# A change to a kernel

A Trainium2 kernel in raw Bass. Each change is traced through the code before it is run; then its result is given, and at the end why.

## The inputs

From the reference program:

~~~python
D_MODEL = 1024
BATCH = 1
SEQ = 512
DEPTH = 1
DEC_BATCH = 1
DEC_SEQ = 32
PAST_LEN = 512
CHUNK = 64
LEFT_CHUNKS = 8
BAND_LEFT = LEFT_CHUNKS * CHUNK
BAND = BAND_LEFT + CHUNK
N_HEADS_A = 8
HEAD_DIM_A = 64
D_ATTN = N_HEADS_A * HEAD_DIM_A
REL_CLIP = 128
N_REL = REL_CLIP + CHUNK
N_HEADS_B = 8
HEAD_DIM_B = 64
D_RWKV = N_HEADS_B * HEAD_DIM_B
DECAY_RANK = 64
ICLR_RANK = 64
GATE_RANK = 128
SHIFT_COLS = 3 * D_RWKV + DECAY_RANK + ICLR_RANK + GATE_RANK
N_BRANCH = 2
PROJ_COLS = 3 * D_ATTN + SHIFT_COLS + N_BRANCH * D_MODEL
D_FF = -(-8 * D_MODEL // (3 * 256)) * 256
RMS_EPS = 1e-6
GN_EPS = 64e-5
NEG_INF = -1e30
kernel_name = 'chunk_hybrid_stream_step'
_drawn_inputs = setup_inputs
def setup_inputs(seed: int = 0) -> dict:
    key = jax.random.key(seed)
    ks = iter(jax.random.split(key, 40))
    nrm = lambda shape, s: jax.random.normal(next(ks), shape, jnp.float32) * s
    W = min(BAND_LEFT, PAST_LEN)
    return {
        'x_prompt': nrm((BATCH, SEQ, D_MODEL), 1.0),
        'x_sample': nrm((DEC_BATCH, DEC_SEQ, D_MODEL), 1.0),
        'cache_attn_k': nrm((DEPTH, DEC_BATCH, W, N_HEADS_A, HEAD_DIM_A), 1.0),
        'cache_attn_v': nrm((DEPTH, DEC_BATCH, W, N_HEADS_A, HEAD_DIM_A), 1.0),
        'state_wkv': nrm((DEPTH, DEC_BATCH, N_HEADS_B, HEAD_DIM_B, HEAD_DIM_B), 0.5),
        'state_shift': nrm((DEPTH, DEC_BATCH, SHIFT_COLS), 1.0),
        'c_prompt': nrm((BATCH, D_MODEL), 1.0),
        'c_sample': nrm((DEC_BATCH, D_MODEL), 1.0),
        'w_ada': nrm((DEPTH, D_MODEL, 6 * D_MODEL), 0.5 * D_MODEL ** -0.5),
        'b_ada': nrm((DEPTH, 6 * D_MODEL), 0.02),
        'g_norm': 1.0 + nrm((DEPTH, 2, D_MODEL), 0.05),
        'w_in': nrm((DEPTH, D_MODEL, PROJ_COLS), D_MODEL ** -0.5),
        'rel_bias': nrm((DEPTH, N_HEADS_A, N_REL), 0.5),
        'mu': jax.random.uniform(next(ks), (DEPTH, SHIFT_COLS), jnp.float32),
        'w0': nrm((DEPTH, D_RWKV), 0.5),
        'w_decay_up': nrm((DEPTH, DECAY_RANK, D_RWKV), 0.5 * DECAY_RANK ** -0.5),
        'a0': nrm((DEPTH, D_RWKV), 0.5),
        'w_iclr_up': nrm((DEPTH, ICLR_RANK, D_RWKV), 0.5 * ICLR_RANK ** -0.5),
        'w_rg_up': nrm((DEPTH, GATE_RANK, D_RWKV), GATE_RANK ** -0.5),
        'k_k': 0.85 + nrm((DEPTH, D_RWKV), 0.1),
        'k_a': 1.0 + nrm((DEPTH, D_RWKV), 0.1),
        'r_k': nrm((DEPTH, N_HEADS_B, HEAD_DIM_B), 0.1),
        'gn_g': 1.0 + nrm((DEPTH, D_RWKV), 0.05),
        'gn_b': nrm((DEPTH, D_RWKV), 0.02),
        'w_out_attn': nrm((DEPTH, D_ATTN, D_MODEL), D_ATTN ** -0.5),
        'w_out_rwkv': nrm((DEPTH, D_RWKV, D_MODEL), D_RWKV ** -0.5),
        'w_out': nrm((DEPTH, D_MODEL, D_MODEL), D_MODEL ** -0.5),
        'w_ffn_in': nrm((DEPTH, D_MODEL, 2 * D_FF), D_MODEL ** -0.5),
        'w_ffn_out': nrm((DEPTH, D_FF, D_MODEL), D_FF ** -0.5),
        'g_final': 1.0 + nrm((D_MODEL,), 0.05),
    }
def setup_inputs(seed=0):
    import zlib
    import numpy as np
    out = dict(_drawn_inputs(seed))
    spreads = {}
    factors = {'cache_attn_k': 5.523,
     'cache_attn_v': 4.749,
     'state_wkv': 2.713,
     'state_shift': 3.541,
     'rel_bias': 5.99,
     'gn_g': 8.0,
     'gn_b': 41.46}
    for name, (base, spread) in spreads.items():
        noise = np.random.default_rng([zlib.crc32(name.encode()), seed]).standard_normal(out[name].shape)
        drawn = base * np.exp(spread * noise) if base else spread * noise
        out[name] = __import__('jax').numpy.asarray(drawn.astype(out[name].dtype))
    for name, factor in factors.items():
        out[name] = (out[name] * factor).astype(out[name].dtype)
    return out
~~~

## The kernel

This version passes the check below. Parts that the changes do not touch are left out, as marked.

~~~python
from contextlib import ExitStack, contextmanager
import concourse.bass as bass
from concourse import mybir
F32 = mybir.dt.float32
F32R = mybir.dt.float32r
ACT = mybir.ActivationFunctionType
ALU = mybir.AluOpType
AX = mybir.AxisListType.X
P = 128
KAPPA = 0.6065306597126334
RMS_EPS, GN_EPS, KK_MIN, NEG = 1e-6, 64e-5, 1e-24, -1e30
class Chain:
# ... lines 13 to 20 left out
        before = self.base + self.n
# ... lines 22 to 26 left out
def build(nc, x_prompt, x_sample, cache_k, cache_v, state_wkv, state_shift, c_prompt, c_sample, w_ada, b_ada,
# ... lines 28 to 33 left out
    L = 64
# ... lines 35 to 39 left out
    NH, DH = 8, 64
# ... lines 41 to 55 left out
    PERS, HH, HL, XT, RAW, HI, LO, ZS, E = 16512, 20224, 37760, 55296, 72832, 89216, 105600, 121984, 152736
    ADDR_EARLY = (HH, HH + 8192, HH + 16384, HH + 24576, ZS, ZS + 8192, ZS + 16384, E + 61440)
    ADDR_LATE = (E + 61440, XT, XT + 8192)
# ... lines 59 to 61 left out
    with ctx:
        def sem(name):
            return ctx.enter_context(nc.semaphore(name))
        at = lambda name, shape, offset, dt=F32: nc.alloc_sbuf_tensor_at(name, shape, dt, offset=offset)
# ... lines 66 to 68 left out
        ident, anti, ones = [at(n, [P, P], PERS + 512 * i) for i, n in enumerate(("ident", "anti", "ones"))]
# ... lines 70 to 80 left out
        xT = at("xT", [P, KD, W], XT)
        x_hi, x_lo = at("x_hi", [P, UC], XT, F32R), at("x_lo", [P, UC], XT + 8192, F32R)
# ... lines 83 to 94 left out
        strictU, inclU, sU32, iU32 = [at(n, [P, L], E + 71488 + 256 * i) for i, n in enumerate(
# ... lines 96 to 105 left out
        ada_w = [at(f"ada_w{k}", [P, UC], a) for k, a in enumerate(ADDR_EARLY)]
        ada_l = [at(f"ada_l{q}", [P, UC], a) for q, a in enumerate(ADDR_LATE)]
# ... lines 108 to 118 left out
        def made(q):
# ... lines 120 to 123 left out
            yield from row((HI, HL)[q], (
                ("ATs", 2, L), ("BDs", 4, L), ("CTs", 2, L), ("XX", 4, L), ("Pb", 2, L), ("KC", 2, P)))
            yield from row((LO, HL + 4608)[q], (("WU", 2, P), ("tk", 3, P)))
        ATs, BDs, CTs, XX, Pb, KC, WU, tk = zip(made(0), made(1))
        X, XT = [x[:, 0:2] for x in XX], [x[:, 2:4] for x in XX]
        SLOT1 = [a + 8192 + 2208 * i for a in (HI, LO, RAW) for i in range(3)]
        sets = [[at(f"{n}{q}", [P, W + (n == "E1")], a) for n, a in zip(("kt", "bh", "kh", "bl", "kl", "rt", "E1"), places)]
                for q, places in enumerate((SLOT1[0:7], [HH + 2208 * i for i in range(7)]))]
# ... lines 132 to 135 left out
        four = [at(n, [P, HP, TS], HL + 13312 + 512 * i) for i, n in enumerate(
# ... lines 137 to 175 left out
        ps = ctx.enter_context(nc.psum_tensor("ps", [P, 8, 512], F32))
# ... lines 177 to 223 left out
        sc_mm, at_ev, tk_ev, masked, cv_mm, cv_ev, x0_done = [sem(n) for n in (
            "sc_mm", "at_ev", "tk_ev", "masked", "cv_mm", "cv_ev", "x0_done")]
# ... lines 226 to 228 left out
        lev_x = [sem(f"lev_x{q}") for q in range(2)]
# ... lines 230 to 258 left out
        U_OB = U_OA + NO
        U_WO = U_OB + NO
        U_UP = U_WO + NWO
        U_DN = U_UP + NUP
        KDN = FT // 2
        U_ST, NST = U_UP + 1, NUP - 1
        NPR, NPL, NSM = 7, 3, 4
        PRODUCT_BANK = (0, 2, 0, 3, 0, 3, 0)
        SUM_BANK = {2: 4, 3: 5, 4: 6, 6: 7}
        PLAIN, SUMMED = (0, 1, 5), (2, 4, 3, 6)
        NLATE = (NSEC - 1) * KD
        NFLIP = NSEC + 1
        def late_upto(u):
            return max(0, min(NLATE, -(-NLATE * (u - 1) // 10)))
        T_QKV = 1
        T_MG = T_QKV + 2 * U_MG
        T_OA = T_MG + 2 * NG
        T_OB = T_OA + KD
        T_WO = T_OB + KD
        T_UP = T_WO + 2 * NWO
        T_DN = T_UP
        T_Y = T_DN + KD
        M_OA = U_OA
        M_OB = M_OA + 3 * NO
        M_WO = M_OB + 3 * NO
        M_UP = M_WO + NWO
        TILES = [(t * P, P) for t in range(TT)] + [(S0, TS)]
        BACK = list(range(2 * KD))
        NT, NR_ = HP * TT, 2 * HP
        part = [slice(0, DH), slice(DH, P)]
        def n_levels(n):
            return 5 if n < NT else 4
        def lev_at(n, lev):
            return 5 * (n // 2) + lev
        def bank(q, i):
# ... lines 294 to 299 stand in the diff
            b = (5, 3, 4, 0)[hp]
            return ps[:, b, 256:256 + DH], ps[:, b, 256 + DH:256 + 2 * DH]
        def operands(n):
            if n == NT:
                return [x[:, :, :].rearrange("p a c -> p (a c)") for x in four]
            hp, t = divmod(n, TT)
            c = slice(t * P, (t + 1) * P)
            q = hp % 2
            return [x[:, c] for x in (kt[q], bh[q], kh[q], rt[q], bl[q], kl[q])] + [zs[:, 2 * HP + hp, 1 + t * P:1 + (t + 1) * P]]
        A_S = (0, 6, 12, 18, 25)
        A_PV = (5, 11, 17, 24, 30)
        def head_at(p, after, late=0):
            for t, s in enumerate(A_S):
                for e in range(2):
                    if p == s + after + e + (late if t == 3 else 0):
                        return t, e
            return None
        def scored(t):
            return TILES[t][1], (t + 1) * P if t < TT else T + TS
        def prelude(eng, link, hp, k):
            q = hp % 2
            z = lambda i: zs[:, hp + i * HP, 1:W + 1]
            p1 = lambda c: par[:, c:c + 1]
            k_hp, a_hp, e1 = kk[:, hp, :], aa[:, hp, :], E1[q]
            tt, sts = eng.tensor_tensor, eng.tensor_scalar
            def at_ends(dst, src):
                ends = e1[:, L:T + 1:L].unsqueeze(2).to_broadcast([P, NCH, L])
                ch = lambda x: x[:, 0:T].rearrange("p (c l) -> p c l", l=L)
                tt(ch(dst), ch(src), ends, ALU.mult)
                return tt(dst[:, S0:W], src[:, S0:W], e1[:, W:W + 1].to_broadcast([P, TS]), ALU.mult)
            if k == 0:
                link(sts(kh[q][:, :], a_hp, p1(KAc + hp), omka[:, hp:hp + 1], ALU.mult, ALU.add))
            if k == 1:
                link(tt(kh[q][:, :], kh[q][:, :], z(1), ALU.mult))
            if k == 2:
# ... lines 335 to 369 left out
        def _(sp):
# ... lines 371 to 373 left out
            def columns(w, col, s):
                sp.dma_start(slot(s, 0, 4), w8(w)[:, 0:4, bass.ds(col, UW)]).then_inc(raw_in[s], 16)
                sp.dma_start(slot(s, 4, 8), w8(w)[:, 4:8, bass.ds(col, UW)]).then_inc(raw_in[s], 16)
# ... lines 377 to 477 left out
            def up(i, s):
                sp.wait_ge(lo_done, i - 1)
                for b in range(2):
                    sp.dma_start(slot(s, 0, 8)[:, :, b * P:b * P + P],
                                 w8(w_ffn_in)[:, :, bass.ds(i * P + (b * FF - U_UP * P), P)]).then_inc(raw_in[s], 16)
            def up_blocks(i, s):
                for m, b in enumerate((1, 0)):
                    sp.dma_start(w_raw[:, s, m * KD * P:(m + 1) * KD * P].rearrange("p (k m) -> p k m", k=KD),
                                 w8(w_ffn_in)[:, :, bass.ds(i * P + (b * FF - U_UP * P), P)]).then_inc(raw_in[s], 16)
# ... lines 487 to 497 left out
            def down_load(m, j):
                s = (U_DN + j) % 2
                for a, b in ((0, KDN // 2), (KDN // 2, KDN)):
                    sp.dma_start(dn(s, a, b), wd[:, j * KDN + a:j * KDN + b, bass.ds(m * P, P)])\
# ... lines 502 to 510 left out
            for t, (_, rows) in enumerate(TILES):
# ... lines 512 to 522 left out
        def _(pool):
# ... lines 524 to 532 left out
            def low(i, s, cols=UC):
# ... lines 534 to 536 left out
                pool.tensor_tensor(w_lo[:, s, 0:cols], w_raw[:, s, 0:cols], w_hi[:, s, 0:cols].bitcast(F32),
                                   ALU.subtract).then_inc(lo_done, 1)
            def low_in_four(i, s):
                pool.wait_ge(hi_done, i + 1)
                pool.wait_ge(unit_mm, i - 1)
                for b in range(0, UC, UC // 4):
                    ins = pool.tensor_tensor(w_lo[:, s, b:b + UC // 4], w_raw[:, s, b:b + UC // 4],
                                             w_hi[:, s, b:b + UC // 4].bitcast(F32), ALU.subtract)
# ... lines 545 to 552 left out
            def keep(m):
                for c in range(2):
                    i = pool.tensor_copy(m[part[c], :], full[part[c], c * L:(c + 1) * L])
# ... lines 556 to 613 left out
            def attn_low(hp):
                pool.wait_ge(oah_done, hp + 1)
                pool.tensor_tensor(oal[:, hp, :], oaT[:, hp, :], oah[:, hp, :].bitcast(F32), ALU.subtract)\
# ... lines 617 to 656 left out
            pool.tensor_tensor(x_lo[:, :], w_raw[:, (U_OB + 1) % 2, :], x_hi[:, :].bitcast(F32), ALU.subtract)\
                .then_inc(lo_done, 1)
            def token_low(c):
                pool.wait_ge(th_done, TH + c + 1)
                for b in range(0, 4, 2):
                    ins = pool.tensor_tensor(tl[:, b:b + 2, c, :], tq[:, c % 2, b:b + 2, :], th[:, b:b + 2, c, :].bitcast(F32),
                                             ALU.subtract)
# ... lines 664 to 669 left out
            def blocks_low(i, s):
                for p in PLAIN:
# ... lines 672 to 674 left out
                    pool.tensor_tensor(slot_of(ws_lo, p), block_source(s, p), slot_of(ws_hi, p).bitcast(F32), ALU.subtract)                        .then_inc(wslo_done, 1)
            two_by_two(pool, U_ST, NST, blocks_low)
            def down_low(i, s):
                pool.wait_ge(hi_done, i + (1 - NST))
                pool.wait_ge(unit_mm, i - (1 + NST))
                pool.tensor_tensor(w_lo[:, 1 - s, 0:KDN * P], w_raw[:, s, 0:KDN * P],
                                   w_hi[:, 1 - s, 0:KDN * P].bitcast(F32), ALU.subtract).then_inc(lo_done, 1)
            two_by_two(pool, U_DN + 2, NDN - 2, down_low)
        @block.scalar
        def _(act):
# ... lines 685 to 698 left out
            for t, (_, rows_) in enumerate(TILES):
# ... lines 700 to 712 left out
            def high(i, s, cols=UC):
# ... lines 714 to 716 left out
                act.activation(w_hi[:, s, 0:cols], w_raw[:, s, 0:cols], ACT.Copy).then_inc(hi_done, 1)
# ... lines 718 to 720 left out
            for k in range(KD):
                act.activation(hh[:, k, 0:H], xn[:, k, 0:H], ACT.Copy, scale=gsc[:, 0, k, 0:1]).then_inc(hh_done, 1)
            high(1, 1)
            act.wait_ge(xd_free, 4)
            for k in range(KD):
                act.activation(hh[:, k, H:S0], xn[:, k, H:S0], ACT.Copy, scale=gsc[:, 0, k, 0:1])
                act.activation(hh[:, k, S0:W], xn[:, k, S0:W], ACT.Copy, scale=gsc[:, 0, k, 1:2]).then_inc(hh_done, 1)
# ... lines 728 to 730 left out
            act.activation(hh[:, :, T:T + 2], mod[:, SH1:SH1 + KD, :], ACT.Copy).then_inc(hh_done, 1)
            act.wait_ge(ext_made, 1)
            act.dma_start(ext_d, rbx[:, 0:EXT]).then_inc(ext_out, 16)
            def projected(n, q, dst, done, count, func=ACT.Identity, scale=1.0):
# ... lines 735 to 738 left out
                act.activation(c, ps[:, b, T - H:T - H + 2], ACT.Copy, scale=scale).then_inc(sh_ev, 1)
# ... lines 740 to 754 left out
            def k_store(t):
# ... lines 756 to 759 left out
                act.activation(ktok[0:rows_, t % 2, :], ps[0:rows_, 4, :], ACT.Copy).then_inc(ktok_ev, 1)
# ... lines 761 to 763 left out
            for i in range(U_MG):
# ... lines 765 to 771 left out
                if i == 1:
                    act.wait_ge(ext_out, 16)
                    act.dma_start(skew_d, bass.AP(tensor=ext_d.tensor, offset=0, ap=[[0, P], [EXT, NH], [1, EXT]]))\
                       .then_inc(skew_out, 16)
                if i == 4:
                    act.wait_ge(skew_out, 16)
                    act.dma_start(bias[:, :, :], bass.AP(tensor=skew_d.tensor, offset=P - 1,
# ... lines 779 to 803 left out
            for g in range(NG):
# ... lines 805 to 819 left out
                    act.wait_ge(kkv, 1)
                    act.activation(ss8[:, :], ss8[:, :], ACT.Sqrt).then_inc(rkk, 1)
                for m in range(2):
                    if g:
                        act.wait_ge(g_out[m], 16 * g + 16)
                    projected(2 * i + m, m, gst[:, m, :], (tile_mm, unit_mm)[m], i + 1, ACT.Sigmoid)
                    if m == 0 and 1 <= g <= HP:
                        act.wait_ge(gate_mm, g)
                        if g >= 2:
                            act.wait_ge(rg_out, RG_OUT + 16 * (g - 1))
                        act.activation(halves(rg_sb[:, :]), pair(3), ACT.Copy).then_inc(rg_ev, 1)
                        act.wait_ge(rg_ev, RG_EV + g)
                        act.dma_start(g_d[2 * KD + g - 1], rg_sb[:, :]).then_inc(rg_out, 16)
                if g == NG - 2:
                    act.wait_ge(lo_done, U_OA - 1)
                    decays(0)
                if g < HP:
                    for j, (dst, b) in enumerate(((cs, W0), (aa, A0))):
                        act.wait_ge(up_mm, 2 * g + j + 1)
                        act.activation(halves(dst[:, g, :]), pair(2 + j), ACT.Sigmoid,
                                       bias=par[:, b + g:b + g + 1]).then_inc(up_ev, 1)
                if g == 4:
                    act.wait_ge(shift_mm, 1)
                    act.activation(shrow[:, :], ps[0:2 * ZT, 6, 0:P], ACT.Copy).then_inc(shift_st, 1)
                    act.wait_ge(shift_st, 1)
                    rowsof = lambda o: o[0, 0].rearrange("(t p) -> t p", p=P)
                    act.dma_start(rowsof(nshift_prompt), shrow[0:ZT, :]).then_inc(shift_out, 16)
                    act.dma_start(rowsof(nshift_sample), shrow[ZT:2 * ZT, :]).then_inc(shift_out, 16)
            act.dma_start(stv[:, :, :], state_wkv[0, 0].rearrange("(a e) v k -> (e v) a k", e=2)).then_inc(st_in, 16)
            def a_turned(n):
                q = n % 2
                act.wait_ge(sc_mm, n + 1)
                act.activation(KC[q][:, :, 0:DH], squares(bank(q, 2), 0, 2), ACT.Copy)
                act.activation(tk[q][:, :, :], bank(q, 2)[:, P:4 * P].rearrange("p (i c) -> p i c", i=3), ACT.Copy)\
                   .then_inc(tk_ev, 1)
# ... lines 855 to 861 stand in the diff
                act.activation(KC[q][:, :, DH:P], squares(bank(q, 2), 0, 2), ACT.Copy).then_inc(cv_ev, 1)
            def a_wu(n):
                q = n % 2
                act.wait_ge(wu_mm, n + 1)
                act.activation(WU[q][:, :, :], bank(q, 2)[:, 0:2 * P].rearrange("p (e c) -> p e c", e=2), ACT.Copy,
                               scale=-1.0).then_inc(wu_ev, 1)
            def a_out(n):
                (hp, t), q = divmod(n, TT), n % 2
                for c, b in enumerate((bank(q, 1), bank(q, 2)[:, 2 * L:])):
                    act.wait_ge((gm_mm, gm_dve)[c], n + 1)
                    c0 = 1 + t * P + c * L
                    act.activation(zs[:, 2 * HP + hp, c0:c0 + L], b[:, 0:L], ACT.Copy)
                    i = act.activation(NN[:, hp, 2 * t + c, :], b[:, L:2 * L], ACT.Copy)
                i.then_inc(gm_act, 1)
            def a_exp(hp, t, e):
                rows_, n = scored(t)
                act.wait_ge(s_biased, 2 * (hp * KS + t) + e + 1)
                v = s_sb[0:rows_, e, 0:n]
                act.activation(v, v, ACT.Exp, bias=rsum[0:rows_, e, 1:2], scale=-1.0, accum_out=rsum[0:rows_, e, 0:1])\
                   .then_inc(p_done, 1)
            def a_turned_p(hp, t, e):
                i = hp * KS + t
                n = (t + 1) * P if t < TT else TT * TS
                act.wait_ge(pt_mm, 2 * i + e + 1)
                if i and e == 0:
                    act.wait_ge(o_mm, i)
                if t == TT:
                    act.activation(pt_sb[0:TS, e, n:n + TS], ps[0:TS, 6 + e, n:n + TS], ACT.Copy)
                act.activation(pt_sb[:, e, 0:n], ps[:, 6 + e, 0:n], ACT.Copy).then_inc(pt_ev, 1)
            def a_values(hp, t):
                c0, rows_ = TILES[t]
                act.wait_ge(o_mm, hp * KS + t + 1)
                act.activation(oaT[:, hp, c0:c0 + rows_], ps[:, 6, 0:rows_], ACT.Copy).then_inc(o_ev, 1)
            def a_attn(u):
                hp, p = divmod(u, 32)
# ... lines 897 to 904 left out
                if p == A_PV[2]:
                    act.wait_ge(kct_mm, hp + 1)
                    act.activation(kcT[:, :], ps[:, 7, :], ACT.Copy).then_inc(kct_ev, 1)
                if p == 31:
                    act.wait_ge(o_ev, hp * KS + KS)
                    act.activation(oah[:, hp, :], oaT[:, hp, :], ACT.Copy).then_inc(oah_done, 1)
# ... lines 911 to 942 left out
            for c, b in enumerate((bank(0, 1), bank(0, 2)[:, 2 * L:])):
                i = act.activation(zs[:, 2 * HP + 2 * c:2 * HP + 2 * c + 2, 1 + S0:1 + W],
                                   b[:, 0:L].rearrange("p (a c) -> p a c", a=2), ACT.Copy)
# ... lines 946 to 957 left out
            act.activation(x_hi[:, :], w_raw[:, s, :], ACT.Copy).then_inc(hi_done, 1)
# ... lines 959 to 963 left out
            for m in range(HP):
                act.wait_ge(ob_f32, m + 1)
                act.activation(obh[:, m, :], sqy[m][:, :], ACT.Copy).then_inc(obh_done, 1)
            for k in range(KD):
                act.wait_ge(mg_f32, k + 1)
                act.activation(mgh[:, k, :], mt1[:, k, :], ACT.Copy).then_inc(mgh_done, 1)
                if k == KD // 2 - 1:
                    high(U_WO, U_WO % 2)
            def tile2(k):
# ... lines 973 to 976 left out
                act.activation(a[:, 0:T], xT[:, k, 0:T], ACT.Copy, scale=gsc[:, 1, k, 0:1])
                act.activation(a[:, S0:W], xT[:, k, S0:W], ACT.Copy, scale=gsc[:, 1, k, 1:2])
                act.activation(a[:, T:T + 2], mod[:, SH2 + k, :], ACT.Copy).then_inc(h_f32, 1)
                act.wait_ge(h_f32, k + 1)
                act.activation(hh[:, k, :], a, ACT.Copy).then_inc(hh_done, 1)
# ... lines 982 to 984 left out
            def token_high(c):
                act.wait_ge(tq_done, TQ + 4 * c + 4)
                act.activation(th[:, :, c, :], tq[:, c % 2, :, :], ACT.Copy).then_inc(th_done, 1)
            def block_high(i, s, p):
# ... lines 989 to 996 left out
                act.activation(slot_of(ws_hi, p), block_source(s, p), ACT.Copy).then_inc(wshi_done, 1)
# ... lines 998 to 1013 left out
            def kept(i, s, which):
# ... lines 1015 to 1018 left out
                act.activation(rest[:, which, :], product_out(s, p), ACT.Copy).then_inc(rest_ev, 1)
# ... lines 1020 to 1040 left out
            def down_high(i, s):
# ... lines 1042 to 1046 left out
                act.activation(w_hi[:, 1 - s, 0:KDN * P], w_raw[:, s, 0:KDN * P], ACT.Copy).then_inc(hi_done, 1)
            def act_high(c):
                act.wait_ge(prod_mm, PROD + LAST + (1 if c < KD else 5 if c < 12 else 3 if c < 14 else 7))
                act.wait_ge(act_f32, c + 1)
                act.activation(act_hi(c), a_f[:, c, :], ACT.Copy).then_inc(ah_done, 1)
# ... lines 1052 to 1068 left out
            for t, (_, rows_) in enumerate(TILES):
# ... lines 1070 to 1077 left out
        def _(dve):
# ... lines 1079 to 1086 left out
            for t, (c0, rows_) in enumerate(TILES):
# ... lines 1088 to 1111 left out
            def norm0():
# ... lines 1113 to 1117 left out
                low_part = lambda k, a, z, c: stt(hl[:, k, a:z], xn[:, k, a:z], gsc[:, 0, k, c:c + 1],
                                                  hh[:, k, a:z].bitcast(F32), ALU.mult, ALU.subtract)
# ... lines 1120 to 1135 left out
                tt(hl[:, :, T:T + 2], mod[:, SH1:SH1 + KD, :], hh[:, :, T:T + 2].bitcast(F32), ALU.subtract)\
# ... lines 1137 to 1162 left out
            for t, (_, rows_) in enumerate(TILES):
# ... lines 1164 to 1177 left out
            def shift(t, q):
                return tt(pz[:, q, :], zs[:, t, 0:W], zs[:, t, 1:W + 1], ALU.subtract)
# ... lines 1180 to 1215 left out
            for k in range(11):
                prelude(dve, link, 0, k)
                if k in (4, 6):
                    kk_scaled(2 + k // 6)
            dve.wait_ge(kk_ready, HP - 1)
            dve.wait_ge(hp_free, 1)
            def v_bonus(hp):
                dve.wait_ge(bon_mm, hp + 1)
                z = lambda i: zs[:, hp + i * HP, 1:W + 1]
                for h in range(2):
                    tt(z(1)[:, h * H:(h + 1) * H], ps[:, 1 + 3 * h, 0:H], z(2)[:, h * H:(h + 1) * H], ALU.mult)
            def v_masks(n):
                q = n % 2
                bc = lambda m, k: m[:, :].unsqueeze(1).to_broadcast([P, k, L])
                strict = strictU if n < NT else sU32
                pairs = lambda x: x.rearrange("p e (i c) -> p e i c", i=2)
                dve.wait_ge(sc_mm, n + 1)
                tt(CTs[q][:, :, :], both_heads(q, 0, 1), bc(strict, 2), ALU.mult).then_inc(ct_done, 1)
                tt(XX[q][:, :, :].rearrange("p (i e) c -> p e i c", i=2), pairs(both_heads(q, 1, 2)),
                   nM0[:, :, :].unsqueeze(1).to_broadcast([P, 2, 2, L]), ALU.mult).then_inc(masked, 1)
                dve.wait_ge(masked, n + 1)
                tt(XX[q][:, :, :], XX[q][:, :, :], bc(dg2, 4), ALU.add).then_inc(x0_done, 1)
            def v_reads(n):
                q = n % 2
                incl = inclU if n < NT else iU32
                pairs = lambda x: x.rearrange("p e (i c) -> p e i c", i=2)
                dve.wait_ge(at_ev, n + 1)
                tt(BDs[q][:, :, :].rearrange("p (i e) c -> p e i c", i=2), pairs(both_heads(q, 3, 2)),
                   incl[:, :].unsqueeze(1).unsqueeze(1).to_broadcast([P, 2, 2, L]), ALU.mult)
            def v_level_p(n, lev):
                q = n % 2
                dve.wait_ge(lev_p_mm[q], lev_at(n, lev) + 1)
                tt(Pb[q][:, :, :], squares(bank(q, 2), 4, 2), lmask[:, lev, :].unsqueeze(1).to_broadcast([P, 2, L]),
                   ALU.mult).then_inc(lev_p[q], 1)
            def v_level_x(n, lev):
                q, s = n % 2, 2 << lev
                dve.wait_ge(lev_x_mm[q], lev_at(n, lev) + 1)
                if lev < n_levels(n) - 1:
                    both = lambda x: bass.AP(tensor=x.tensor, offset=x.offset,
                                             ap=[list(x.ap[0]), [2 * L + s, 2], [2 * s, L // s], [1, s]])
                    x = both(XX[q][:, :, :])
                    tt(x, x, both(bank(q, 0)), ALU.subtract).then_inc(lev_x[q], 1)
                else:
                    v = lambda a: a.rearrange("p u (b h s) -> p u b h s", h=2, s=s)[:, :, :, 1, :]
                    tt(v(XT[q]), v(XT[q]), v(squares(bank(q, 0), 2, 2)), ALU.subtract).then_inc(lev_x[q], 1)
            def v_out(n):
                (hp, t), q = divmod(n, TT), n % 2
                e1 = E1[hp % 2]
                dve.wait_ge(gm_mm, n + 1)
                for c, b in enumerate((bank(q, 0), bank(q, 2))):
                    c0 = t * P + c * L
                    tt(zs[:, hp, 1 + c0:1 + c0 + L], b[:, 0:L], rt[hp % 2][:, c0:c0 + L], ALU.add)
                    i = stt(MT[:, hp, 2 * t + c, :], dg2[:, :], e1[:, c0 + L:c0 + L + 1], b[:, L:2 * L], ALU.mult, ALU.add)
                i.then_inc(gm_dve, 1)
            HUGE = 3.0e38
            def low_of(out, x, y, first, low):
                return dve.tensor_tensor_reduce(out=out, in0=x, in1=y, scale=-1.0, scalar=first, op0=ALU.add, op1=ALU.min,
                                                accum_out=low)
            def v_scores(hp, t, e):
                rows_, n = scored(t)
                i = hp * KS + t
                dve.wait_ge(s_mm, i + 1)
                if i:
                    dve.wait_ge(pt_mm, 2 * i - 1 + e)
                b = lambda m0, m1: bias[0:rows_, hp * 2 + e, m0:m1]
                s = lambda a, z: s_sb[0:rows_, e, a:z]
                low = rsum[0:rows_, e, 1:2]
                if t < TT:
                    low_of(s(0, n), ps[0:rows_, 6 + e, 0:n], b(T - n, T), HUGE, low).then_inc(s_biased, 1)
                else:
                    dve.wait_ge(own_ev, 2 * hp + e + 1)
                    link(low_of(s(0, P), ps[0:rows_, 6 + e, 0:P], b(0, P), rsum[0:rows_, e, 3:4], low))
                    low_of(s(P, T), ps[0:rows_, 6 + e, P:T], b(0, T - P), low, low).then_inc(s_biased, 1)
            def v_own(hp, e):
                dve.wait_ge(own_mm, 2 * hp + e + 1)
                if hp:
                    dve.wait_ge(pt_mm, 2 * hp * KS)
                low_of(s_sb[0:TS, e, T:T + TS], ps[0:TS, 7, e * TS:(e + 1) * TS],
                       bias[0:TS, hp * 2 + e, T - P:T - P + TS], HUGE, rsum[0:TS, e, 3:4]).then_inc(own_ev, 1)
            def v_scale(hp, t, e):
                rows_, n = scored(t)
                i = 2 * (hp * KS + t) + e + 1
                dve.wait_ge(p_done, i)
# ... lines 1299 to 1365 left out
            for c, b in enumerate((bank(0, 0), bank(0, 2))):
# ... lines 1367 to 1409 left out
            for m in range(HP + 1):
# ... lines 1411 to 1416 left out
                if m:
                    dve.wait_ge(obh_done, m)
                    tt(obl[:, m - 1, :], sqy[m - 1][:, :], obh[:, m - 1, :].bitcast(F32), ALU.subtract)\
                        .then_inc(ob_done, 1)
            def merged_low(i):
                dve.wait_ge(mgh_done, i + 1)
                tt(mgl[:, i, :], mt1[:, i, :], mgh[:, i, :].bitcast(F32), ALU.subtract).then_inc(mg_done, 1)
# ... lines 1424 to 1439 left out
            def residual(q, k, gt):
                g = lambda s: mod[:, bass.ds(k + gt, 1), s:s + 1].rearrange("p a b -> p (a b)")
# ... lines 1442 to 1446 left out
            def token_sums(c):
# ... lines 1448 to 1451 left out
                tt(t1, b12, b11, ALU.subtract).then_inc(tq_done, 1)
                tt(t3, b12, b22, ALU.subtract).then_inc(tq_done, 1)
                dve.wait_ge(tq_done, TQ + 4 * c + 1)
                tt(t2, b22, t1, ALU.subtract).then_inc(tq_done, 1)
                dve.wait_ge(tq_done, TQ + 4 * c + 3)
                tt(t4, b21, t2, ALU.subtract).then_inc(tq_done, 1)
            for k in range(KD):
# ... lines 1459 to 1468 left out
                tt(hl[:, k, :], a, hh[:, k, :].bitcast(F32), ALU.subtract).then_inc(h2_done, 1)
# ... lines 1470 to 1474 left out
            def raw_sums(i, s):
# ... lines 1476 to 1479 left out
                tt(block_source(s, 3), a21, a11, ALU.subtract).then_inc(wsum_done, 1)
                tt(block_source(s, 4), a21, a22, ALU.add).then_inc(wsum_done, 1)
            def second_sums(i, s):
# ... lines 1483 to 1488 left out
                tt(block_source(s, 6), raw_block(s, 0, 1), s2, ALU.subtract).then_inc(wsum_done, 1)
            def block_low(i, s, p):
                dve.wait_ge(wshi_done, i * NPR + (WSHI + p + 1 - U_ST * NPR))
                tt(slot_of(ws_lo, p), block_source(s, p), slot_of(ws_hi, p).bitcast(F32), ALU.subtract).then_inc(dlo_done, 1)
# ... lines 1493 to 1496 left out
            def activated(i):
                k = i - U_UP
                a = a_f[:, k, :] if isinstance(k, int) else a_f[:, bass.ds(k, 1), :].rearrange("p a c -> p (a c)")
# ... lines 1500 to 1551 left out
            def act_low(c):
                dve.wait_ge(ah_done, c + 1)
                tt(al[:, c, :], a_f[:, c, :], act_hi(c).bitcast(F32), ALU.subtract).then_inc(act_done, 1)
            def first_down_low(i, s):
                dve.wait_ge(hi_done, i + 1 - NST)
                tt(w_lo[:, 1 - s, 0:KDN * P], w_raw[:, s, 0:KDN * P], w_hi[:, 1 - s, 0:KDN * P].bitcast(F32), ALU.subtract)                    .then_inc(lo_done, 1)
# ... lines 1558 to 1606 left out
        def _(pe):
            def mm(out, lhsT, rhs, start=True, stop=True):
                return pe.matmul(out, lhsT, rhs, start=start, stop=stop)
# ... lines 1610 to 1617 left out
            for t, (_, rows_) in enumerate(TILES):
# ... lines 1619 to 1633 left out
            def rstd_spread():
                pe.wait_ge(diag_done, KS)
                for t, (c0, rows_) in enumerate(TILES):
                    for a, z in ((c0, min(c0 + rows_, H)), (max(c0, H), c0 + rows_)):
                        if a < z:
                            ins = mm(ps[:, 4 + a // H, a % H:a % H + z - a], ones[0:rows_, :], diag[0:rows_, t, a - c0:z - c0])
                ins.then_inc(xd_mm, 1)
            def ada(rows_, sec, k):
                for j in range(4):
                    ins = mm(ps[32 * j:32 * j + 32, ACC[sec], :], sc2[:, k, :], rows_[:, j * 512:(j + 1) * 512],
# ... lines 1644 to 1650 left out
            def early(n):
# ... lines 1652 to 1655 left out
                for j in range(4):
                    c = (j // 2) * D + (j % 2) * 512
                    ins = mm(ps[32 * j:32 * j + 32, ACC[0], :], sc2[:, 2 * a + j // 2, :], ada_w[n][:, c:c + 512],
# ... lines 1659 to 1676 left out
            def product(n, q, s, terms, first=True, last=True, ws=None):
# ... lines 1678 to 1680 left out
                for i, (c, xh, xl) in enumerate(terms):
                    for j, (w, x) in enumerate(((hi, xh), (hi, xl), (lo, xh))):
                        for h in range(2):
                            ins = mm(ps[:, 2 * q + h, 0:H], w[:, c:c + P], x[:, h * H:(h + 1) * H],
                                     first and i == 0 and j == 0, last and i == len(terms) - 1 and j == 2)
                return ins
            def unit(i, s, n0, tiles, between=lambda: None):
                pe.wait_ge(lo_done, i + 1)
                for j, terms in enumerate(tiles):
# ... lines 1690 to 1695 left out
            def column_half(i, m, h, b, js=range(3), k0=0, k1=KD):
                for j in js:
                    w, x = ((w_hi, hh), (w_hi, hl), (w_lo, hh))[j]
                    for k in range(k0, k1):
                        ins = mm(ps[:, b, 0:H], w[:, i, k * UW + m * P:k * UW + (m + 1) * P], x[:, k, h * H:(h + 1) * H],
# ... lines 1701 to 1754 left out
            def rg_product(m):
# ... lines 1756 to 1758 left out
                for h in range(2):
                    ins = mm(ps[:, 6 + h, 0:H], wrg[:, m * P:(m + 1) * P], zs[:, ZT - 1, 1 + h * H:1 + (h + 1) * H])
                ins.then_inc(gate_mm, 1)
            def kk_spread(m0):
                for m in range(m0, m0 + 2):
# ... lines 1764 to 1766 left out
                    for h in range(2):
                        ins = mm(ps[:, b + h, 0:H], indT[32 * h:32 * h + 32, m, :], ss8[32 * h:32 * h + 32, :])
                    ins.then_inc(kkb_mm, 1)
            for g in range(NG):
# ... lines 1771 to 1778 left out
                if g < HP:
# ... lines 1780 to 1782 left out
                    for h in range(2):
                        for j in range(2):
                            rank = slice(j * DH, (j + 1) * DH)
                            ins = mm(ps[:, 4 + 2 * j + h, 0:H], wup[rank, g * P:(g + 1) * P],
                                     zs[rank, ZT - 2, 1 + h * H:1 + (h + 1) * H])
                            if h:
                                ins.then_inc(up_mm, 1)
                if g == 4:
                    pe.wait_ge(up_ev, 2 * HP)
                    pe.wait_ge(rw_consts, 2)
                    pe.wait_ge(zs_ready, 1)
                    pe.wait_ge(rg_ev, RG_EV + HP)
                    pe.transpose(ps[0:2 * ZT, 6, 0:P], shst[:, :, :].rearrange("p s t -> p (s t)"), ident[:, :])\
                      .then_inc(shift_mm, 1)
                if g in (4, 5):
                    for m in range(2 * g - 8, 2 * g - 6):
                        pe.wait_ge(kksq, m + 1)
                        for h in range(2):
                            ins = mm(ps[32 * h:32 * h + 32, 4, 0:H], ind[:, m, :], pz[:, m % 2, h * H:(h + 1) * H],
                                     m == 0, m == HP - 1)
                        ins.then_inc(kk_mm, 1)
                if g == 6:
                    pe.wait_ge(rkk, 1)
                    pe.wait_ge(shift_st, 1)
                    kk_spread(0)
            pe.wait_ge(pair_free, T_OA - 1)
            pe.wait_ge(kk_ready, HP - 1)
            pe.wait_ge(hp_free, 1)
            pe.wait_ge(mod_ready, 1)
            def bonus(hp):
                pe.wait_ge(rk_done, hp + 1)
                for h in range(2):
                    ins = mm(ps[:, 1 + 3 * h, 0:H], bones[:, :], kb[:, h * H:(h + 1) * H])
                ins.then_inc(bon_mm, 1)
            def p_scores(n):
                q = n % 2
                kt_, bh_, kh_, rt_, bl_, kl_, v_ = operands(n)
                if n >= 2:
                    pe.wait_ge(gm_dve, n - 1)
                    pe.wait_ge(gm_act, n - 1)
                if n < NT:
# ... lines 1824 to 1834 stand in the diff
            def p_cv(n):
                q = n % 2
                pe.wait_ge(ct_done, CT + n + 1)
                pe.wait_ge(tk_ev, n + 1)
                for e in range(2):
                    for c in range(2):
                        ins = mm(bank(q, 2)[part[c], e * DH:(e + 1) * DH], CTs[q][part[c], e, :], tk[q][part[c], 2, part[e]])
                ins.then_inc(cv_mm, 1)
            def p_level_p(n, lev):
                q = n % 2
                if lev == 0:
                    pe.wait_ge(x0_done, n + 1)
                    pe.wait_ge(at_ev, n + 1)
                    pe.wait_ge(cv_ev, n + 1)
                else:
# ... lines 1850 to 1856 stand in the diff
                pe.wait_ge(lev_p[q], lev_at(n, lev) + 1)
                o = bank(q, 0)
# ... lines 1859 to 1865 stand in the diff
            def p_wu(n):
                q = n % 2
                pe.wait_ge(lev_x[q], lev_at(n, n_levels(n)))
                for e in range(2):
                    for c in range(2):
                        ins = mm(bank(q, 2)[part[c], e * P:(e + 1) * P], XT[q][part[c], e, :], KC[q][part[c], e, :])
                ins.then_inc(wu_mm, 1)
            def p_chunks(q, rows_, om, on):
                w_, b_ = WU[q], tk[q]
                each = [(r, e, i) for i, r in enumerate(rows_) for e in range(2)]
                for r, e, i in each:
                    mm(om[i][part[e]], w_[r, e, 0:DH], b_[r, 0, part[e]])
                for r, e, i in each:
                    mm(on[i][part[e]], b_[r, 1, part[e]], b_[r, 2, part[e]], True, False)
                for r, e, i in each:
                    ins = mm(on[i][part[e]], b_[r, 0, part[e]], w_[r, e, DH:P], False, True)
                return ins
            def p_whole(q):
                w_, b_, k_ = WU[q], tk[q], BDs[q]
                each = [(c, e) for c in range(2) for e in range(2)]
                ro, yo = (bank(q, 0), bank(q, 2)), (bank(q, 1), bank(q, 2)[:, 2 * L:])
                for c, e in each:
                    mm(ro[c][part[e], 0:L], w_[part[c], e, 0:DH], k_[part[c], e, :])
                for c, e in each:
                    mm(yo[c][part[e], 0:L], b_[part[c], 2, part[e]], k_[part[c], 2 + e, :], True, False)
                for c, e in each:
                    mm(yo[c][part[e], 0:L], w_[part[c], e, DH:P], k_[part[c], e, :], False, True)
            def p_out(n):
                q = n % 2
                pe.wait_ge(wu_ev, n + 1)
                p_whole(q)
                p_chunks(q, part, (bank(q, 0)[:, L:2 * L], bank(q, 2)[:, L:2 * L]),
                         (bank(q, 1)[:, L:2 * L], bank(q, 2)[:, 3 * L:4 * L])).then_inc(gm_mm, 1)
            def scores(hp, t):
                c0, rows_ = TILES[t]
                i = hp * KS + t
                if i:
# ... lines 1903 to 1907 left out
                for e in range(2):
                    q_ = qk[part[e], hp, c0:c0 + rows_]
                    if t < TT:
                        ins = mm(ps[:, 6 + e, 0:c0 + P], q_, qk[part[e], HP + hp, 0:c0 + P])
                    else:
                        ins = mm(ps[0:rows_, 6 + e, :], q_, kcT[part[e], :])
                ins.then_inc(s_mm, 1)
            def own_scores(hp, e):
                mm(ps[0:TS, 7, e * TS:(e + 1) * TS], qk[part[e], hp, S0:W], qk[part[e], HP + hp, S0:W]).then_inc(own_mm, 1)
# ... lines 1917 to 1925 left out
            def values(hp, t):
                rows_ = TILES[t][1]
                c = [slice(hp * P + e * DH, hp * P + (e + 1) * DH) for e in range(2)]
                o = [ps[part[e], 6, 0:rows_] for e in range(2)]
# ... lines 1930 to 1932 left out
                for b in range(min(t + 1, TT)):
                    for e in range(2):
                        v = vtok[:, b, c[e]] if t < TT else vcs[:, b, part[e]]
                        ins = mm(o[e], v, pt_sb[:, e, b * rows_:(b + 1) * rows_], b == 0, b == t)
                if t == TT:
                    for e in range(2):
                        ins = mm(o[e], vtok[0:TS, TT, c[e]], pt_sb[0:TS, e, TT * TS:(TT + 1) * TS], False, True)
# ... lines 1940 to 1982 left out
            def flip(b, src, done):
                for a in range(HP):
                    for e in range(2):
                        ins = mm(ps[part[e], b, a * DH:(a + 1) * DH], src[part[e], a, :], ident[part[e], part[e]])
# ... lines 1987 to 2000 left out
            def chain(c):
                pe.wait_ge(chain_ev, c)
                for a in range(HP):
                    for e in range(2):
                        ins = mm(ps[part[e], 3 + c % 2, a * DH:(a + 1) * DH],
                                 MT[part[e], a, c, :] if c < NCH else MT4[part[e], a, :],
                                 SS[part[e], c if c < NCH else NCH + 1, a, :])
# ... lines 2008 to 2029 left out
            ins = p_chunks(0, [slice(32 * hp, 32 * hp + 32) for hp in range(HP)], *zip(*[sample_out(hp) for hp in range(HP)]))
# ... lines 2031 to 2041 left out
            for m in range(HP):
# ... lines 2043 to 2046 left out
                for c in range(1, NCH):
                    for e in range(2):
                        mm(ps[part[e], q, c * L:(c + 1) * L], SS[part[e], c, m, :],
                           zs[part[e], m, 1 + c * L:1 + (c + 1) * L])
                for e in range(2):
                    ins = mm(ps[part[e], q + 1, 0:TS], SS[part[e], NCH + 1, m, :], zs[part[e], m, 1 + S0:1 + W])
                ins.then_inc(y_mm, 1)
            for m in range(HP):
# ... lines 2055 to 2059 left out
                for h in range(2):
                    ins = mm(ps[:, b + h, 0:H], bones[:, :], zs[:, 2 * HP + m, 1 + h * H:1 + (h + 1) * H])
# ... lines 2062 to 2064 left out
            for m in range(HP):
                pe.wait_ge(ysq, m + 1)
                for h in range(2):
                    ins = mm(ps[32 * h:32 * h + 32, 4, 0:H], ind[:, m, :], sqy[m][:, h * H:(h + 1) * H],
# ... lines 2069 to 2075 left out
            def spread(m):
                if m >= 2:
                    pe.wait_ge(ob_f32, m - 1)
                for h in range(2):
                    ins = mm(ps[:, 4 * (m % 2) + h, 0:H], indT2[32 * h:32 * h + 32, m, :], ss8b[32 * h:32 * h + 32, :])
# ... lines 2081 to 2094 left out
            def first_out():
                pe.wait_ge(lo_done, U_WO + 1)
                for k in range(KD):
                    pe.wait_ge(mg_done, k + 1)
                    for m in range(2):
                        if k == 0:
                            pe.wait_ge(pair_free, T_WO - 2)
                        for j, (w, x) in enumerate(((w_hi, mgh), (w_hi, mgl), (w_lo, mgh))):
                            for h in range(2):
                                ins = mm(ps[:, 2 * m + h, 0:H], w[:, U_WO % 2, k * UW + m * P:k * UW + (m + 1) * P],
# ... lines 2105 to 2107 left out
            def sum_square(k):
                pe.wait_ge(sq_done, KS + k + 1)
                for h in range(2):
                    ins = mm(ps[:, 4 + h, 0:H], ones[:, :], sq_a[:, k % 2, h * H:(h + 1) * H], k == 0, k == KD - 1)
# ... lines 2112 to 2123 left out
            for k in range(KD):
# ... lines 2125 to 2127 left out
                for t, m in enumerate((1, 0)):
                    c = k * UW + m * P
                    for j, (w, x) in enumerate(((w_hi, hh), (w_hi, hl), (w_lo, hh))):
                        for h in range(2):
                            ins = mm(ps[:, 2 * t + h, 0:H], w[:, U_UP % 2, c:c + P],
# ... lines 2133 to 2135 left out
            def seven(i, s):
# ... lines 2137 to 2140 left out
                for p, x in enumerate((b11, b21, t2, t3, t1, t4, b22)):
# ... lines 2142 to 2151 left out
                    for c in range(HK):
                        w = slice(p * QB + c * P, p * QB + (c + 1) * P)
                        for j, (wt, xt) in enumerate(((ws_hi, xh), (ws_hi, xl), (ws_lo, xh))):
# ... lines 2155 to 2168 left out
            for part_ in range(2):
                pe.wait_ge(lo_done, U_DN - NST + part_ + 1)
                for c, term in enumerate(down_terms(part_)):
# ... lines 2172 to 2190 left out
            for h in range(2):
                for c in range(KDN):
                    hi, lo = act_hi(KDN + c)[:, h * H:(h + 1) * H], al[:, KDN + c, h * H:(h + 1) * H]
                    for j, (w, x) in enumerate(((w_hi, hi), (w_hi, lo), (w_lo, hi))):
                        ins = mm(ps[:, 2 + h, 0:H], w[:, 1, c * P:c * P + P], x, False, c == KDN - 1 and j == 2)
# ... lines 2196 to 2212 left out
def kernel(**inputs):
# ... lines 2214 to 2227 left out
    for i, shape in enumerate(outs):
# ... lines 2229 to 2232 left out
~~~

## The check

Each version is built for the chip and then run in the instruction-level simulator with its race detector on. The run must end, and the outputs must be finite and agree with the reference within bounds. A version can fail by a data race, a semaphore race, a deadlock, NaN or inf, wrong values, a read of memory that it has not written, or a refusal by the build. The simulator fills memory that was never written with NaN and refuses most reads of bytes that still belong to an earlier tile. The race detector takes semaphore waits and drains, with what follows from them, as order. Queue order serves between TensorE's matmuls and transposes, except in the row-tile case below; on another engine it does not order a compute instruction's write after an earlier compute instruction's read, whatever the distance. It also counts as data races, when nothing orders them, two engines on one PSUM bank and 32-partition quadrant, reads included; two matmuls from different row tiles of one tiling mode into one bank and quadrant; and two Pool instructions in which different Q7 cores both read or both write the same 16 partitions, the cores being counted from each operand's start partition. A wait on an engine's compute instruction covers its earlier compute instructions. Most reads of SBUF or PSUM bytes last written under another tensor's name are refused, padding included.

## Change 1, to the kernel above

~~~diff
--- before.py
+++ after.py
@@ -294,6 +294,7 @@
             return ps[:, 3 * q + i, :]
         def squares(b, k, n):
             return b[:, k * L:(k + n) * L].rearrange("p (n c) -> p n c", n=n)
+        SWAPPED = (1, 5)
         def both_heads(q, k, n):
             return ps[:, 3 * q:3 * q + 2, k * L:(k + n) * L]
         def sample_out(hp):
@@ -855,7 +856,7 @@
             def a_at(n):
                 q = n % 2
                 act.wait_ge(masked, n + 1)
-                act.activation(ATs[q][:, :, :], both_heads(q, 2, 1), ACT.Copy).then_inc(at_ev, 1)
+                act.activation(ATs[q][:, :, :], both_heads(q, SWAPPED[1], 1), ACT.Copy).then_inc(at_ev, 1)
             def a_cv(n):
                 q = n % 2
                 act.wait_ge(cv_mm, n + 1)
@@ -1824,11 +1825,11 @@
                     pe.wait_ge(ew_done, n // TT + 1)
                 else:
                     pe.wait_ge(saved, HP)
-                for i, (x, y) in enumerate(((kh_, kt_), (kt_, bh_), (bh_, kt_), (bh_, rt_), (kh_, rt_))):
+                for i, (x, y) in enumerate(((kh_, kt_), (kt_, bh_), (bh_, kt_), (bh_, rt_), (kh_, rt_), (bh_, kt_))):
                     for c in range(2):
                         for e in range(2):
-                            cols = slice(c * L, (c + 1) * L)
-                            mm(bank(q, e)[part[c], i * L:(i + 1) * L], x[part[e], cols], y[part[e], cols])
+                            cols, rows_ = slice(c * L, (c + 1) * L), part[1 - c if i in SWAPPED else c]
+                            mm(bank(q, e)[rows_, i * L:(i + 1) * L], x[part[e], cols], y[part[e], cols])
                 for i, x in enumerate((kt_, bl_, kl_, v_)):
                     ins = pe.transpose(bank(q, 2)[:, i * P:(i + 1) * P], x, ident[:, :])
                 ins.then_inc(sc_mm, 1)
@@ -1850,7 +1851,7 @@
                     pe.wait_ge(lev_x[q], lev_at(n, lev))
                 for e in range(2):
                     for c in range(2):
-                        ins = mm(bank(q, 2)[part[c], (4 + e) * L:(5 + e) * L], ATs[q][part[c], e, :], X[q][part[c], e, :])
+                        ins = mm(bank(q, 2)[part[c], (4 + e) * L:(5 + e) * L], ATs[q][part[1 - c], e, :], X[q][part[1 - c], e, :])
                 ins.then_inc(lev_p_mm[q], 1)
             def p_level_x(n, lev):
                 q = n % 2
@@ -1859,7 +1860,7 @@
                 for e in range(2):
                     if lev < n_levels(n) - 1:
                         for c in range(2):
-                            mm(o[part[c], e * L:(e + 1) * L], XT[q][part[c], e, :], Pb[q][part[c], e, :])
+                            mm(o[part[1 - c], e * L:(e + 1) * L], XT[q][part[c], e, :], Pb[q][part[c], e, :])
                     for c in range(2):
                         ins = mm(o[part[c], (2 + e) * L:(3 + e) * L], Pb[q][part[c], e, :], XT[q][part[c], e, :])
                 ins.then_inc(lev_x_mm[q], 1)
~~~

### Trace

**Step 1. The hunks, in order.**
- Hunk 1 adds `SWAPPED = (1, 5)`, a tuple of product indices.
- Hunk 2 (`a_at`) fills `ATs[q]` from `both_heads(q, 5, 1)` instead of product 2: columns 320 to 383 of banks 3q and 3q+1.
- Hunk 3 (`p_scores`) adds a sixth product, (bh_, kt_), at columns 320:384 of `bank(q, e)`. Products 1 and 5 go to `part[1 - c]`.
- Hunk 4 (`p_level_p`) reads `ATs` and `X` at `part[1 - c]` and still writes `bank(q, 2)[part[c], ...]`.
- Hunk 5 (`p_level_x`) writes the X product to `o[part[1 - c], e * L:(e + 1) * L]` of `bank(q, 0)`, with operands still at `part[c]`. The XT product is unchanged.
- No semaphore is added or removed.

**Step 2. The sixth product: space, writer, legality.** A bank holds 512 fp32 columns, and 6·64 = 384, so it fits. The bytes `a_at` now reads are written by the i = 5 matmuls before the four transposes, the last of which carries `sc_mm`. `a_at` waits `masked >= n + 1`; DVE increments that after its own `sc_mm` wait, and matmuls start and complete in program order. Both 64-row halves are written, since c runs over 0 and 1. The read is therefore of written data, ordered by the chain sc_mm, masked, at_ev.

**Step 3. Row tiles in `p_scores`.** Does a swapped output put two row tiles into one bank and quadrant? The operands are at `part[e]`, so the row tile is e, and the bank is `bank(q, e)`. For q = 0, e = 0 uses bank 0 alone and e = 1 uses bank 1 alone. Swapping c changes only the column tile. Each bank keeps a single row tile, so this loop adds no collision. The output start partitions are 0 or 64, both legal column tiles.

**Step 4. DVE and ScalarE on banks 0 and 1.** `v_masks` reads products 0 to 2, then increments `masked`; `a_at` reads after it. `v_reads` reads products 3 and 4 (columns 192:320) after `at_ev >= n + 1`. The two readers stay apart on each bank, and columns 320:384 are outside both DVE reads. `p_level_p` at level 0 waits `x0_done`, `at_ev` and `cv_ev`, which covers the readers of its bank and operands.

**Step 5. Is the algebra kept?** Product 1, kt.T @ bh, becomes X, with chunk c now on `part[1 - c]`. Product 2, bh.T @ kt, becomes XT and stays on `part[c]`. ATs comes from product 5, the same numbers as product 2 with halves exchanged.
- Level P: lhsT `ATs[part[1 - c]]` and rhs `X[part[1 - c]]` are both chunk c, output on `part[c]`. Right.
- Level X: `XT[part[c]]` with `Pb[part[c]]` gives the X update of chunk c, sent to `part[1 - c]`, where X of chunk c lives. Right.
- The XT update remains on `part[c]`. `v_level_x` subtracts partition by partition through `both(...)`, and each half meets its own chunk.

`nM0`, `dg2` and `lmask` must be alike in both halves for the masks to hold. Their construction is left out, so that is not decided here.

**Step 6. Row tiles in `p_level_p`.** Inputs at `part[1 - c]` give row tile 1 - c; output `part[c]` of `bank(q, 2)`. Partitions 0:64 of bank 2 receive only row tile 1, and partitions 64:128 only row tile 0. Within the call each quadrant has one row tile. An earlier writer of that bank with the other row tile is `p_cv` (row tile c into `part[c]`), and the level 0 wait `cv_ev >= n + 1` stands between: ScalarE increments it after waiting `cv_mm`, which the last `p_cv` matmul carries. Later levels write after earlier P results with the same row tiles. After the last level, `p_wu` writes bank 2 with row tile c into `part[c]`; it waits `lev_x`, which follows `lev_x_mm`, issued after the `lev_p` wait. That crossing is ordered too.

**Step 7. Row tiles in `p_level_x`.** Does one quadrant of bank 0 now meet two row tiles? Take n = 0, lev = 0, q = 0. `n_levels(0)` is 5, so the `if lev < n_levels(n) - 1` branch runs. `o = bank(0, 0)` is ps bank 0. The issue order for e = 0 is:
1. c = 0: operands on partitions 0:64 (row tile 0), output `o[64:128, 0:64]`.
2. c = 1: operands on 64:128 (row tile 64), output `o[0:64, 0:64]`.
3. c = 0, XT product: row tile 0, output `o[0:64, 128:192]`.
4. c = 1, XT product: row tile 64, output `o[64:128, 128:192]`.

Matmuls 1 and 4 both write bank 0, partitions 64:128, from row tiles 0 and 64. Matmuls 2 and 3 both write partitions 0:64, from row tiles 64 and 0. All have K = 64 and M = 64, one tiling mode. The columns differ, but that does not separate them: the PSUM page of the Trainium skill says two TensorE writes from different row tiles of one tiling mode into one bank and quadrant raise the collision, and that different row tiles may not use one bank at once, with software left to synchronise them.

**Step 8. Does anything order them?** The waits are before the loops: `lev_p[q] >= lev_at(n, lev) + 1`. Inside the loops printed in the diff there is no wait, and the only increment is on the last matmul (`lev_x_mm`). Program order could be claimed, but the check excludes queue order across row tiles. Before the change the first product wrote `o[part[c]]`, so each quadrant saw only row tile c and the question did not arise. The crossing is therefore new and open.

**Step 9. How often.** A middle trip, n = 7, lev = 2 (q = 1), repeats it on bank 3. At the last trip, n = 16 has 4 levels, so lev 0 to 2 collide and lev 3 runs only the XT products, one row tile per quadrant. At lev = 4 of an ordinary n the swapped product is skipped as well. Every other level of every n has the crossing.

**Step 10. The remaining row-tile users.** `p_whole` and `p_chunks` give each c its own bank (`ro`, `yo`, `om`, `on`), reached after `wu_ev`. The change adds no crossing there.

**Step 11. Weighing.** The arithmetic appears preserved, and the new reads are written and ordered. The certain fault is in `p_level_x`: its first call issues unordered writes from row tiles 0 and 64 into the same bank 0 quadrants. It does not depend on a schedule, and a race report is expected before any output comparison. The forecast is a data race of the PSUM bank kind.

Verdict before the run: it fails with a data race (chance of passing: 4 in 100).

### Result

The version failed with a data race.

~~~text
PsumBankConflict: PSUM bank conflict (core 0): PE WRITE(ps) and the earlier PE WRITE(ps) both use PSUM bank 0, partitions 0-31, and nothing orders them: the earlier instruction is PE instruction #2371 and engine PE is only synchronized with PE instructions through #2364. PSUM collision: two Tensor Engine matmuls from different row tiles (stationary operands at SBUF partitions 64 and 0, tiling mode 64x64) write the same PSUM bank quadrant (partitions 0-63 and 0-63) without ordering. The PE array runs different row tiles of one tiling mode concurrently; on trn2 this is NRT error 1004 (PSUM_COLLISION) at 4 or more fp32 columns per matmul and silently wrong sums at 1-2 columns.
Prior Instruction I-7216 :  PE Matmult out=[dt.float32@ps_set:[[4096, 64], [1, 64]]] in=[dt.float32@Pb0_131_set+8192:[[128, 64], [1, 64]], dt.float32@XX0_129_set+16512:[[256, 64], [1, 64]]] start_tensor_calc=True stop_tensor_calc=True tile_size=(64, 64) tile_position=(64, 0) 
Current Instruction I-7217 :  PE Matmult out=[dt.float32@ps_set+128:[[4096, 64], [1, 64]]] in=[dt.float32@XX0_129_set+128:[[256, 64], [1, 64]], dt.float32@Pb0_131_set:[[128, 64], [1, 64]]] start_tensor_calc=True stop_tensor_calc=True tile_size=(64, 64) tile_position=(0, 0) 
~~~

## Trying a fix

Step 7 found this: I-7216 is its matmul 2 (row tile 64, `XX0` from +16512) and I-7217 its matmul 3 (row tile 0, `ps_set+128`), both writing bank 0, partitions 0-63. The swapped product needs a bank whose row tiles already cross: `bank(q, 2)`, as `p_level_p` does.

~~~diff
--- before.py
+++ after.py
@@ -1252,12 +1252,8 @@
                 q, s = n % 2, 2 << lev
                 dve.wait_ge(lev_x_mm[q], lev_at(n, lev) + 1)
+                v = lambda a, k: a.rearrange("p u (b h s) -> p u b h s", h=2, s=s)[:, :, :, k, :]
                 if lev < n_levels(n) - 1:
-                    both = lambda x: bass.AP(tensor=x.tensor, offset=x.offset,
-                                             ap=[list(x.ap[0]), [2 * L + s, 2], [2 * s, L // s], [1, s]])
-                    x = both(XX[q][:, :, :])
-                    tt(x, x, both(bank(q, 0)), ALU.subtract).then_inc(lev_x[q], 1)
-                else:
-                    v = lambda a: a.rearrange("p u (b h s) -> p u b h s", h=2, s=s)[:, :, :, 1, :]
-                    tt(v(XT[q]), v(XT[q]), v(squares(bank(q, 0), 2, 2)), ALU.subtract).then_inc(lev_x[q], 1)
+                    tt(v(X[q], 0), v(X[q], 0), v(squares(bank(q, 2), 0, 2), 0), ALU.subtract)
+                tt(v(XT[q], 1), v(XT[q], 1), v(squares(bank(q, 0), 2, 2), 1), ALU.subtract).then_inc(lev_x[q], 1)
             def v_out(n):
                 (hp, t), q = divmod(n, TT), n % 2
@@ -1861,5 +1857,5 @@
                     if lev < n_levels(n) - 1:
                         for c in range(2):
-                            mm(o[part[1 - c], e * L:(e + 1) * L], XT[q][part[c], e, :], Pb[q][part[c], e, :])
+                            mm(bank(q, 2)[part[1 - c], e * L:(e + 1) * L], XT[q][part[c], e, :], Pb[q][part[c], e, :])
                     for c in range(2):
                         ins = mm(o[part[c], (2 + e) * L:(3 + e) * L], Pb[q][part[c], e, :], XT[q][part[c], e, :])
~~~

In `bank(q, 2)` both level products now send each row tile to the opposite half, while `bank(q, 0)` keeps XT straight. Columns 0:128 are free after `cv_ev`, and `lev_x` separates them from `p_wu`. The two DVE subtractions cover the halves that `both` covered, and one increment still covers both. What remains at risk is a mask that differs between halves, which the race could have hidden, or a left-out user of these banks; both seem unlikely. Chance of passing: 87 in 100.

The patched version passed the check.

The pass confirms that splitting the two products between banks closes the race and keeps the values; it was not run on a chip. It is a cure: no wait is added and the swap stays. It gives up the single DVE subtraction through `both`, now two per level except the last. "needs a bank whose row tiles already cross" is too strong: semaphore waits at every change from one product to the other, that from e = 0 to e = 1 included, would also order them.

## Why change 1 failed

The deciding rule is in the check and the message, and the Trainium skill's PSUM page states it too: different row tiles of one tiling mode must not write one bank and quadrant unordered, and disjoint columns do not separate them. Before the change both products wrote `o[part[c]]`, so each quadrant met one row tile.

A chip would be harmed: the page measured error 1004 at 4 or more fp32 columns, and these matmuls write 64. This kernel on a chip: not run.

The trace in hindsight. The forecast was right. Step 7 decided it, and step 8 correctly found no wait inside the loops.

Step 5 asks too much in one point: `lmask` multiplies `Pb`, which stays on `part[c]`, so the swap does not need it to be alike in both halves. It needs that of `nM0` and `dg2`, whose construction is in unprinted lines. The failing result does not settle it, but the patched version keeps the swapped halves and passes, so the values hold in the simulator. That pass also supports steps 3, 6 and 10, whose accesses remain. The matmul 1 and 4 crossing of step 7 is not named by the message, though it follows from the same rule.

To carry over. When a change moves a matmul's output to the other partition half while its operands stay, or its operands while its output stays, list for every other matmul into that bank the row tile per quadrant. Wherever two row tiles of one tiling mode meet, whatever their columns, require an order from semaphore waits or drains, or else a different bank or quadrant.
